# A change to a kernel

A Trainium2 kernel in raw Bass. Each change is traced through the code before it is run; then its result is given, and at the end why.

## The inputs

From the reference program:

~~~python
D_MODEL = 1024
BATCH = 1
SEQ = 512
DEPTH = 2
HEAD_DIM = 64
N_HEADS_A = D_MODEL // (2 * HEAD_DIM)
N_HEADS_B = D_MODEL // (2 * HEAD_DIM)
N_HEADS_C = D_MODEL // (2 * HEAD_DIM)
A_WIDTH = N_HEADS_A * HEAD_DIM
B_WIDTH = N_HEADS_B * HEAD_DIM
HYB_IN = 3 * A_WIDTH + 3 * B_WIDTH + N_HEADS_B
DIFF_QK = 2 * N_HEADS_C * HEAD_DIM
DIFF_V = N_HEADS_C * 2 * HEAD_DIM
D_FF = 2816
CONV_WIDTH = 3
ROPE_THETA = 10000.0
DILATED_PATTERNS = ((128, 1), (512, 4), (2048, 16))
BLOCK_Q = 128
NORM_EPS = 1e-6
SUBLN_EPS = 1e-5
N_EVEN = (DEPTH + 1) // 2
N_ODD = DEPTH // 2
D_MIX = D_MODEL
W_CONV = D_MIX // 4
W_GLA = D_MIX // 4
W_MLA = D_MIX // 4
W_CFM = D_MIX // 4
SC_WIDTH = 3
GLA_HEADS = 4
GLA_DV = W_GLA // GLA_HEADS
GLA_DK = GLA_DV // 2
GLA_LOWRANK = 16
GLA_TAU = 16.0
GLA_CHUNK = 64
MLA_HEADS = 4
MLA_V_DIM = W_MLA // MLA_HEADS
MLA_NOPE = 64
MLA_ROPE = 32
MLA_Q_RANK = 256
MLA_KV_RANK = 128
ROPE_BASE = 10000.0
Q_BLOCK = 128
CFM_WIDTH = 31
FFN_CONV_WIDTH = 3
def setup_inputs(seed=0):
    out = dict(first_inputs(seed))
    for name, value in second_inputs(seed + 1).items():
        if name != "x":
            out[name + "_2"] = value
    return out
def setup_inputs(seed=0):
    import zlib
    import numpy as np
    out = dict(_drawn_inputs(seed))
    spreads = {}
    factors = {'diff_subln': 3.844,
     'ffn_conv_b': 6.098,
     'b_gla_a_2': 8.0,
     'g_gla_head_2': 8.0,
     'g_mla_q_2': 8.0,
     'g_mla_kv_2': 7.305,
     'g_cfm_ln_2': 8.0,
     'b_cfm_ln_2': 8.0,
     'g_branch_2': 5.26}
    for name, (base, spread) in spreads.items():
        noise = np.random.default_rng([zlib.crc32(name.encode()), seed]).standard_normal(out[name].shape)
        drawn = base * np.exp(spread * noise) if base else spread * noise
        out[name] = __import__('jax').numpy.asarray(drawn.astype(out[name].dtype))
    for name, factor in factors.items():
        out[name] = (out[name] * factor).astype(out[name].dtype)
    return out
~~~

## The kernel

This version passes the check below. Parts that the changes do not touch are left out, as marked.

~~~python
import math
from contextlib import ExitStack
import concourse.bass as bass
from concourse import mybir
import numpy as np
F32 = mybir.dt.float32
F32R = mybir.dt.float32r
I32 = mybir.dt.int32
U8 = mybir.dt.uint8
ALU = mybir.AluOpType
ACT = mybir.ActivationFunctionType
P = 128
T = 512
NB = T // P
D = 1024
KD = D // P
FF = 2816
FC = FF // P
HC = FC // 2
DH = 64
# ... lines 21 to 24 left out
NEG, BIG = -1e30, 3e38
W8, W11 = KD * P, HC * P
ROW = 4 * T
ARENA = 21056
PAD = 2
CFM_W = 31
CPAD = CFM_W // 2
GLA_DK, GLA_TAU, RANK = 32, 16.0, 16
# ... lines 33 to 37 left out
KH = KD // 2
GROUPS = [("hyb_in", B1_IN, W8), ("out0a", KD, KH * P), ("out0b", KD, KH * P), *ffn_groups(0),
# ... lines 40 to 42 left out
FIRST = {name: sum(t for _, t, _ in GROUPS[:n]) for n, (name, _, _) in enumerate(GROUPS)}
WIDTH = [w for _, t, w in GROUPS for _ in range(t)]
TILES = len(WIDTH)
(M_GA, M_GATE, M_A, M_GK, M_GQ, M_GV, M_CKV, M_CQ, M_KR, M_SC, M_SH, M_SB, M_GG) = (
    0, 1, 3, 5, 6, 7, 9, 10, 12, 13, 15, 17, 19)
POST_HYB = 0
POST_DIFF = POST_HYB + 8 + 64 + 8
POST_NORM = POST_DIFF + 8 + 32
POST_MIX = POST_NORM + 8
# ... lines 52 to 58 left out
        for name, at in SUMS_BEFORE.items():
# ... lines 60 to 63 left out
MIX_ORDER = mixer_posts()
MIX_POSTS = len(MIX_ORDER)
# ... lines 66 to 69 left out
class Index:
    def __init__(self, n, i=None):
        self.n, self.i, self.slot = n, i, n % 2
    def at(self, k):
        return self.n + k if self.i is None else self.n + k + 2 * self.i
    def turn(self, k=0, by=1):
        v = by * (self.n // 2 + k)
        return v if self.i is None else v + by * self.i
    def after(self, k):
        return Index(self.n + k, self.i)
# ... lines 80 to 82 left out
def wait(eng, sem, value):
    if not isinstance(value, int) or value > 0:
        eng.wait_ge(sem, value)
class Link:
    def __init__(self, eng, sem):
        self.eng, self.sem, self.n, self.i, self.per = eng, sem, 0, None, 0
# ... lines 89 to 100 left out
        self.i, self.per, self.start = i, per, self.n
# ... lines 102 to 106 left out
        self.at, self.n = {}, 0
    def add(self, name, columns):
        self.at[name] = self.n
        self.n += columns
VEC = Vectors()
# ... lines 112 to 129 left out
def allocate(nc, ctx):
    b = Buffers()
    def sb(name, shape, dtype=F32):
        return ctx.enter_context(nc.sbuf_tensor(name, shape, dtype))
    b.vec = sb("vec", [P, VEC.n])
    b.glmask = sb("glmask", [P, GLA_LEVELS, P], U8)
    b.aup = sb("aup", [P, P])
    b.small = sb("small", [P, 16])
    b.lamp = sb("lamp", [P, 4])
# ... lines 139 to 144 stand in the diff
    b.raw = sb("raw", [P, 2, W11])
    b.whi = sb("whi", [P, 2, W11], F32R)
# ... lines 147 to 155 left out
    b.mixed = sb("mixed", [P, 2, T])
    b.acc = sb("acc", [P, T])
    b.sq = sb("sq", [P, 2, T])
    b.rstd = sb("rstd", [P, T])
    b.mean = sb("mean", [P, T])
    b.ntmp = sb("ntmp", [P, 2, T])
    low_at = nc.sbuf_base
    sb("low", [P, 2 * KD * T])
    arena_at = nc.sbuf_base
# ... lines 165 to 169 left out
    def at(region, name, shape, dtype=F32, offset=0):
        n = int(np.prod(shape[1:]))
        limit = size if region == arena_at else 2 * KD * T
        assert offset + n <= limit, (name, offset + n, limit)
        return nc.alloc_sbuf_tensor_at(name, shape, dtype, offset=region + 4 * offset), (offset + n + 7) // 8 * 8
# ... lines 175 to 179 left out
    b.conv_up, n = at(arena_at, "conv_up", [P, T], F32, n)
    b.silu, n = at(arena_at, "silu", [P, T], F32, n)
# ... lines 182 to 187 stand in the diff
    b.probs, n = at(arena_at, "probs", [P, 6, T], F32, n)
    b.pt, n = at(arena_at, "pt", [P, 2, NB, T], F32, n)
    b.vst, n = at(arena_at, "vst", [P, 2, T], F32, n)
    b.negc, n = at(arena_at, "negc", [P, T], F32, n)
    b.mx, mx = at(arena_at, "mx", [P, MIX_IN, T])
# ... lines 193 to 200 left out
    b.G, b.X, b.S, b.O = (ctx.enter_context(nc.psum_tensor(f"bank_{x}", [P, 2, T], F32)) for x in "GXSO")
    def sem(name):
        return ctx.enter_context(nc.semaphore(name))
# ... lines 204 to 210 left out
    b.mix_w_in = sem("mix_w_in")
    b.stored = sem("stored")
    b.half_free = sem("half_free")
# ... lines 214 to 217 left out
    b.gemm_done = sem("gemm_done")
    b.evacuated = sem("evacuated")
# ... lines 220 to 223 left out
    b.sum_done = sem("sum_done")
    b.rstd_ready = sem("rstd_ready")
# ... lines 226 to 232 stand in the diff
    b.shifted = sem("shifted")
    b.shift_squared = sem("shift_squared")
    b.shift_summed = sem("shift_summed")
    b.first_moment = sem("first_moment")
    b.second_moment = sem("second_moment")
# ... lines 238 to 243 left out
    b.nlo_ready = sem("nlo_ready")
    b.resid_squared = sem("resid_squared")
    b.resid_summed = sem("resid_summed")
    b.conv_done = sem("conv_done")
    b.silu_done = sem("silu_done")
    b.prod_done = sem("prod_done")
# ... lines 250 to 299 left out
    b.loaded = [sem(f"loaded{k}") for k in range(2)]
# ... lines 301 to 307 left out
def v_(b, name, n=0):
    o = VEC.at[name] + n
    return b.vec[:, o:o + 1] if isinstance(o, int) else b.vec[:, bass.ds(o, 1)]
def group_tiles(name):
    return FIRST[name], next(t for n, t, _ in GROUPS if n == name)
def load_tile(sp, b, g, weights, m, width):
    wait(sp, b.lo_ready, g.at(-1))
    sp.dma_start(b.raw[:, g.slot, 0:width], weights[m]).then_inc(b.loaded[g.slot], 16)
X_LOADS = 4
EARLY_TILES = 8
GAINS = VEC.at["conv_w0"]
SQUARE = CONST.at["ident"]
def load_start(sp, b, weights, x, const, vec, lam, glmask, pos):
    def tile(m):
        load_tile(sp, b, Index(m), weights, m, W8)
    per = KD // X_LOADS
# ... lines 324 to 347 left out
def turn_halves(sp, b, a, n):
# ... lines 349 to 360 left out
    half = DH // 2
# ... lines 362 to 364 left out
def load_inputs(sp, b, a, names, weights):
    done = EARLY_TILES if a.n == 0 else 0
    for m in range(done, len(a.tiles) + TURN_LAG):
        if m >= TURN_LAG:
            turn_halves(sp, b, a, m - TURN_LAG)
        name, at = (names[0], m) if m < len(a.tiles) else (names[1], m - len(a.tiles))
        load_tile(sp, b, Index(FIRST[name] + at), weights[name], at, WIDTH[FIRST[name]])
TURN_LAG = 4
# ... lines 373 to 378 stand in the diff
    if (tiles - done) % 2:
        load_tile(sp, b, Index(g0 + tiles - 1), weights, tiles - 1, width)
def split_lo(pool, b, g, width):
    pool.wait_ge(b.hi_ready, g.at(1))
    wait(pool, b.gemm_done, g.at(-1))
    pool.tensor_tensor(b.wlo[:, g.slot, 0:width], b.raw[:, g.slot, 0:width], b.whi[:, g.slot, 0:width],
                       ALU.subtract).then_inc(b.lo_ready, 1)
def split_lo_dve(dve, b, g):
    width = WIDTH[g.n]
# ... lines 388 to 390 left out
def split_lo_group(pool, b, name):
    g0, tiles = group_tiles(name)
# ... lines 393 to 396 left out
    width, done = WIDTH[g0], 0
    if g0 == 0:
        pool.wait_ge(b.lo_ready, 2)
        done = 2
# ... lines 401 to 422 stand in the diff
                       ALU.subtract).then_inc(b.half_lo, 1)
    pool.wait_ge(b.hi_ready, g.n + 1)
# ... lines 425 to 431 stand in the diff
def ramp_second_hi(act, b, g):
    act.wait_ge(b.gemm_done, g.n - 1)
    act.activation(b.whi[:, g.slot, HALF:W8], b.raw[:, g.slot, HALF:W8], ACT.Copy).then_inc(b.hi_ready, 1)
def split_hi(act, b, g, width=None):
    if width is None:
        if g.n >= TILES:
            return
        width = WIDTH[g.n]
    act.wait_ge(b.loaded[g.slot], g.turn(1, 16) if g.i is None else 16 * (g.n // 2 + 1) + 16 * g.i)
    wait(act, b.gemm_done, g.at(-1))
    act.activation(b.whi[:, g.slot, 0:width], b.raw[:, g.slot, 0:width], ACT.Copy).then_inc(b.hi_ready, 1)
def take(act, b, g, dst, scale=1.0, lead=True, width=None, ramp=False):
    act.wait_ge(b.gemm_done, g.at(1))
    act.activation(dst, b.G[:, g.slot, :], ACT.Copy, scale=scale).then_inc(b.evacuated, 1)
    if ramp:
        ramp_second_hi(act, b, g.after(2))
    elif lead:
        split_hi(act, b, g.after(2), width)
# ... lines 450 to 456 stand in the diff
    out = b.G[:, g.slot, :]
    for k in part or range(pieces):
        if ready is not None:
            ready(k)
        w = slice(k * P, (k + 1) * P)
# ... lines 462 to 471 stand in the diff
    def ready(k):
        if q is not None and k == KH:
            norm_sum(pe, b, q)
        pe.wait_ge(b.nlo_ready, nlo + k + 1)
# ... lines 476 to 482 stand in the diff
            gemm(pe, b, Index(g0), b.n_hi, b.n_lo, KD, None, range(k, k + 1), half=(k == KH - 1))
# ... lines 484 to 490 stand in the diff
    between()
    pe.wait_ge(b.lo_ready, g.at(1))
    gemm(pe, b, g, b.n_hi, b.n_lo, KD, None, range(KH, KD))
def norm_sum(pe, b, q):
    pe.wait_ge(b.acc_ready, q + 1)
    if q == 0:
        pe.matmul(b.S[:, 0, :], b.k["ones"], b.acc[:, :], start=True, stop=True).then_inc(b.sum_done, 1)
# ... lines 498 to 516 left out
class Norm:
    def __init__(self, n, group, gain, bias, nhi, split=True):
        self.n, self.g0, self.gain, self.bias, self.nhi, self.split = n, FIRST[group], gain, bias, nhi, split
        self.narrow, self.plain = group.startswith("out"), n == 0
        self.ramp = RAMPS[n] if split else None
        self.names = NARROW_ADDS if self.narrow else WIDE_ADDS
# ... lines 523 to 528 stand in the diff
         Norm(2, "down2b", "ln2_g0", "ln2_b0", 72), Norm(3, "out3b", "ln1_g1", "ln1_b1", 88),
         Norm(4, "down3b", "ln2_g1", "ln2_b1", 96, False)]
def square_at(b, x, k):
# ... lines 532 to 579 stand in the diff
        act.wait_ge(b.evacuated, x.g0 + m + 1)
        if m >= 2:
# ... lines 582 to 590 stand in the diff
        act.wait_ge(b.shifted, 8 * x.n + k + 1)
        if k >= 5:
# ... lines 593 to 598 stand in the diff
    act.activation(b.acc[:, :], b.O[:, 0, :], ACT.Square, scale=1.0 / D).then_inc(b.moment_squared, 1)
    act.wait_ge(b.variance_ready, n + 1)
    act.activation(b.rstd[:, :], b.rstd[:, :], ACT.Ln, bias=b.zero if x.plain else b.eps2).then_inc(b.scale_ready, 1)
    act.wait_ge(b.scale_ready, 2 * n + 1)
    act.activation(b.rstd[:, :], b.rstd[:, :], ACT.Exp, scale=-0.5).then_inc(b.scale_ready, 1)
    def biased(k):
# ... lines 605 to 616 stand in the diff
        ramp_first_hi(act, b, x.ramp)
        biased(KD - 2)
        biased(KD - 1)
def norm_tile_dve(dve, b, x, m):
    n, h = x.n, [b.h[:, k, :] for k in range(KD)]
    def add(dst, one, two, name, before=None, shifted=0, squared=0):
# ... lines 623 to 631 left out
    if m == 1:
        if x.plain:
            dve.wait_ge(b.gained, 2)
        dve.wait_ge(b.evacuated, x.g0 + 2)
        dve.tensor_tensor(b.acc[:, :], h[0], h[1], ALU.add).then_inc(b.part_ready, 1)
    if x.plain and 1 <= m < KD - 1:
        dve.wait_ge(b.plain_squared, m + 1)
# ... lines 639 to 650 stand in the diff
        add(total, total, b.sq[:, 0], "q1", squared=2)
    if x.narrow and m == 5:
# ... lines 653 to 665 left out
    if not x.narrow and m == 6:
        add(acc, acc, h[5], "d5", "d4", shifted=6)
# ... lines 668 to 673 stand in the diff
    def centre(k):
        dve.scalar_tensor_tensor(h[k], b.O[:, 0, :], -1.0 / D, h[k], ALU.mult, ALU.add).then_inc(b.centred, 1)
    def low(k):
        dve.wait_ge(b.nhi_ready, x.nhi + k + 1)
        dve.scalar_tensor_tensor(b.n_lo[:, k, :], h[k], v_(b, x.bias, k), b.n_hi[:, k, :], ALU.add,
                                 ALU.subtract).then_inc(b.nlo_ready, 1)
    dve.wait_ge(b.first_moment, n + 1)
# ... lines 681 to 685 left out
    dve.wait_ge(b.second_moment, n + 1)
    variance = dve.scalar_tensor_tensor(b.rstd[:, :], b.S[:, 1, :], 1.0 / D, b.acc[:, :], ALU.mult, ALU.subtract)
    if x.plain:
        variance.then_inc(b.plain_summed, 1)
        dve.wait_ge(b.plain_summed, 8)
        variance = dve.tensor_tensor(b.rstd[:, :], b.rstd[:, :], b.mixed[:, 1], ALU.add)
    variance.then_inc(b.variance_ready, 1)
# ... lines 693 to 705 stand in the diff
    g0, tiles = group_tiles(name)
    gemm(pe, b, Index(g0), hi, lo, pieces, ready)
    gemm(pe, b, Index(g0 + 1), hi, lo, pieces)
    for i, g, g_next in pairs(pe, g0 + 2, tiles - 2):
        gemm(pe, b, g, hi, lo, pieces)
        gemm(pe, b, g_next, hi, lo, pieces)
def products_act(act, b, name, gain=None):
    g0, tiles = group_tiles(name)
    width = WIDTH[g0]
# ... lines 715 to 723 left out
    for i, g, g_next in pairs(act, g0, tiles - 2):
# ... lines 725 to 729 left out
    g0, tiles = group_tiles(name)
    for i, g, g_next in pairs(dve, g0, tiles):
# ... lines 732 to 736 left out
    g0, tiles = group_tiles(name)
# ... lines 738 to 752 left out
def ffn_up_pe(pe, b, name, nlo, q):
    g0, tiles = group_tiles(name)
    done = 2
# ... lines 756 to 763 stand in the diff
        gemm_n(pe, b, g)
        gemm_n(pe, b, g_next)
# ... lines 766 to 772 stand in the diff
            act.wait_ge(b.conv_done, c + 1)
            act.activation(b.silu[:, :], b.conv[:, :], ACT.Silu).then_inc(b.silu_done, 1)
# ... lines 775 to 793 stand in the diff
    def convolve(dst, src, w, c, bias):
# ... lines 795 to 803 left out
    with dve.Fori(0, passes) as i:
# ... lines 805 to 813 left out
        up = b.up[:, PAD:PAD + T]
        if up_w:
            link(convolve(b.conv_up, b.up, up_w, c, None))
            up = b.conv_up[:, :]
# ... lines 818 to 823 left out
def ffn_pe(pe, b, f, nlo, q=None, norm=None):
    for half, tag in enumerate("ab"):
        ffn_up_pe(pe, b, f"up{f}{tag}", nlo, None if half else q)
        c0 = FC * f + HC * half
        ready = lambda k: pe.wait_ge(b.act_lo, c0 + k + 1)
        if half and norm:
            norm_products_pe(pe, b, norm, b.a_hi, b.a_lo, HC, ready)
        else:
            products_pe(pe, b, f"down{f}{tag}", b.a_hi, b.a_lo, HC, ready)
def ffn_act(act, b, f, gain=None, norm=None):
    for half, tag in enumerate("ab"):
        ffn_up_act(act, b, f"up{f}{tag}", FC * f + HC * half)
        if half and norm:
            for m in range(KD):
                norm_tile_act(act, b, norm, m)
            norm_end_act(act, b, norm)
        else:
            products_act(act, b, f"down{f}{tag}", gain if half else None)
def ffn_dve(dve, b, link, f, gain=None, nhi=0, norm=None):
# ... lines 843 to 846 left out
    for half, tag in enumerate("ab"):
# ... lines 848 to 858 left out
def transpose_pe(pe, b, g, p, src):
    pe.wait_ge(b.evacuated, g.at(1))
    wait(pe, b.x_free[p.slot], p.turn())
    for j in range(NB):
        mm = pe.transpose(b.X[:, p.slot, j * P:(j + 1) * P], src[:, j * P:(j + 1) * P], b.k["ident"])
# ... lines 864 to 912 left out
    link(act.activation(forget(b, 3), forget(b, 2), ACT.Exp, scale=-1.0))
    act.activation(forget(b, 3), forget(b, 3), ACT.Ln, bias=b.one[0:8]).then_inc(b.fox, 1)
# ... lines 915 to 923 left out
def input_gemm_pe(pe, b, a, n, part=None):
# ... lines 925 to 957 left out
    for n, part in a.parts.get(step, ()):
# ... lines 959 to 984 left out
    for at, (n, k) in enumerate((n, k) for n in range(lead, len(tiles)) for k in range(KD)):
        step = at // slices
# ... lines 987 to 1048 left out
    for step in range(a.steps):
# ... lines 1050 to 1080 left out
    for step in range(a.steps):
# ... lines 1082 to 1102 left out
def attention_dve(dve, b, a, link, on_out, also=lambda step: None):
    for step in range(a.steps):
# ... lines 1105 to 1138 left out
        self.n, self.at, self.nlo = n, at, (8, 32)[n]
        self.a, self.b = FIRST[f"out{n}a"], FIRST[f"out{n}b"]
        self.gain, self.squares, self.sums, self.gained = f"ffn_norm{n}", n * KD, n * (KD - 1), (16, 40)[n]
# ... lines 1142 to 1149 left out
        self.g0 = FIRST["hyb_in"]
        plan_inputs(self, HYB_TILES, 4, 6, 4)
        order = []
        for step in range(self.steps):
# ... lines 1154 to 1169 left out
    def tile(self, o):
        return o + (0 if o < 4 else 4)
# ... lines 1172 to 1175 left out
ATT_HYB = HybridPairs(POST_HYB)
# ... lines 1177 to 1182 left out
        self.g0 = FIRST["diff_in"]
        plan_inputs(self, DIFF_TILES, 4, 6, 8)
        order = []
        for step in range(self.steps):
# ... lines 1187 to 1203 left out
ATT_DIFF = DifferentialHeads(POST_DIFF)
# ... lines 1205 to 1218 left out
        mm = pe.matmul(b.S[:, x, 0:a.keys(i)], q, k, start=True, stop=True)
# ... lines 1220 to 1251 left out
    for step in range(a.steps):
# ... lines 1253 to 1276 left out
    for i, g, g_next in pairs(pe, x.b + 2, KD - 2):
# ... lines 1278 to 1281 left out
    for step in range(a.steps):
# ... lines 1283 to 1324 left out
    for step in range(a.steps):
# ... lines 1326 to 1416 left out
        mm = pe.matmul(b.S[:, x, 0:a.keys(i)], b.qk[rows, h, i * P:(i + 1) * P], b.qk[rows, KD + h, 0:a.keys(i)],
                       start=True, stop=True)
# ... lines 1419 to 1424 left out
        mm = pe.matmul(b.O[:, h % 2, j * P:T], b.v[:, j, h * P:(h + 1) * P], b.pt[:, h % 2, j, j * P:T], start=(j == 0),
                       stop=(j == NB - 1), skip_group_check=True)
# ... lines 1427 to 1433 left out
        mm = pe.transpose(b.X[:, p.slot, j * P:(j + 1) * P], b.probs[:, a.small(t, 0), j * P:(j + 1) * P], b.k["ident"])
# ... lines 1435 to 1442 left out
    for step in range(a.steps):
# ... lines 1444 to 1462 left out
    for step in range(a.steps):
# ... lines 1464 to 1514 left out
    for step in range(a.steps):
# ... lines 1516 to 1566 left out
    for part in TWO_PI:
# ... lines 1568 to 1579 left out
LEVELS = (*FAR, *range(GLA_LEVELS))
# ... lines 1581 to 1583 left out
        for part in range(2 if level == FAR[1] else 1):
# ... lines 1585 to 1587 left out
SCAN = scan_uses()
SCAN_ACT = sum(u[3] == "act" for u in SCAN)
SCAN_DVE = len(SCAN) - SCAN_ACT
# ... lines 1591 to 1602 left out
def scan_scores_pe(pe, b, l, which, part=None):
# ... lines 1604 to 1609 left out
        turn = LEVELS.index(which)
        pe.wait_ge(b.g_op, l * len(LEVELS) + turn + 1)
        k, q = (decayed(b, turn)[:, d, :] for d in range(2))
    for first in range(uses[0], uses[-1] + 1, 4):
        part = SCAN[first][2]
# ... lines 1615 to 1631 left out
def scan_copy_act(act, b, l, which, only=None):
    for n in scan_range(which):
        if only is not None and SCAN[n][2] != only:
            continue
        level, h, part, who = SCAN[n]
        act.wait_ge(b.g_score, l * len(SCAN) + n + 1)
        at = h * NB * T
# ... lines 1639 to 1656 left out
def scan_decays_dve(dve, b, link, l, turn):
    half = 2 ** LEVELS[turn]
# ... lines 1659 to 1673 left out
    act.activation(x, x, ACT.Exp, scale=1.0 / GLA_TAU).then_inc(b.g_exp, 1)
# ... lines 1675 to 1679 left out
        at = h * NB * T
# ... lines 1681 to 1689 left out
def free_bank(pe, b, p):
    wait(pe, b.x_free[p.slot], p.turn())
def taken_out(eng, b, p):
    eng.wait_ge(b.x_free[p.slot], p.turn(1))
def ones_pe(pe, b, p, ones, tiles):
    free_bank(pe, b, p)
    for n, x in enumerate(tiles):
        mm = pe.matmul(b.X[:, p.slot, :], b.k[ones], x, start=(n == 0), stop=(n == len(tiles) - 1))
# ... lines 1698 to 1700 left out
MLA_SCALE = (MLA_NOPE + MLA_ROPE) ** -0.5
ATT_MLA = [Attention(2 + l, 4, 1, False, 2, [x_at(l, "ATT", u).n for u in range(16)]) for l in range(LAYERS)]
BRANCHES = ((0, M_SB), (1, M_GK), (3, M_A), (2, M_GV))
SCAN_TILE = 7
LATE_TILES = 19
MIX_OUT_STEP = 14
TAPS = (9, 3, 3, 1, 1, 1, 1, 1, 1, 1, 3, 4)
def mixer_pe(pe, b, l):
# ... lines 1709 to 1724 stand in the diff
        between()
        gemm(pe, b, Index(g0 + m), b.n_hi, b.n_lo, KD, None, range(KH, KD))
    def scores_same():
        pe.wait_ge(b.evacuated, g0 + M_GQ + 1)
# ... lines 1729 to 1731 left out
    for turn, level in enumerate(LEVELS):
# ... lines 1733 to 1754 left out
    for m in UQ_ORDER:
        p = x_at(l, "UQ", m)
        free_bank(pe, b, p)
        for k in range(2):
            mm = pe.matmul(b.X[:, p.slot, :], b.uq[:, k, m * P:(m + 1) * P], b.mx[:, M_CQ + k, :], start=(k == 0),
# ... lines 1760 to 1767 left out
    for pair in range(2):
        for j in range(NB):
            for h in (2 * pair, 2 * pair + 1):
                rows, at = slice(DH * (h % 2), DH * (h % 2) + DH), (h * NB + j) * T
                mm = pe.matmul(b.O[rows, pair, :], b.mx[:, M_GV + pair, j * P + DH * (h % 2):j * P + DH * (h % 2) + DH],
# ... lines 1773 to 1782 left out
    def also(step):
# ... lines 1784 to 1792 left out
        for name, at in SUMS_BEFORE.items():
# ... lines 1794 to 1801 left out
            elif name == "HEAD":
                for j in range(2):
                    pe.wait_ge(b.head_sq, 2 * l + j + 1)
                    ones_pe(pe, b, x_at(l, "HEAD", j), "ones64", [b.mixed[:, j, :]])
# ... lines 1806 to 1821 stand in the diff
def mixer_pool(pool, b, l):
# ... lines 1823 to 1832 stand in the diff
                pool.wait_ge(b.evacuated, g0 + M_GQ + 1)
            x = decayed(b, turn)
            pool.tensor_tensor(x, x, b.mx[:, M_GK:M_GQ + 1, :], ALU.mult).then_inc(b.g_op, 1)
def mixer_act(act, b, link, l, mixw):
    g0 = FIRST[f"mix_in{l}"]
    if l:
        act.wait_ge(b.headed, HEADS0[3])
    act.dma_start(b.uq[:, :, :], mixw[l, :, 0:6 * P].rearrange("p (k m) -> p k m", k=2)).then_inc(b.mix_w_in, 16)
    act.dma_start(b.ukv[:, :], mixw[l, :, 6 * P:10 * P]).then_inc(b.mix_w_in, 16)
    act.dma_start(b.aup[:, :], mixw[l, :, 10 * P:11 * P]).then_inc(b.mix_w_in, 16)
    exp_and_ln(act)
# ... lines 1844 to 1853 stand in the diff
        act.activation(b.gate_in[:, d, :], b.X[:, p.slot, :], ACT.Identity, bias=v_(b, f"gla_b{l}", d)).then_inc(b.x_free[p.slot], 1)
    x = b.gate_in[:, 2:4, :]
# ... lines 1856 to 1862 stand in the diff
        act.activation(y, y, ACT.Sigmoid).then_inc(b.sigmoided, 1)
# ... lines 1864 to 1871 left out
    for turn, level in enumerate(LEVELS):
# ... lines 1873 to 1903 left out
    for m in UQ_ORDER:
        p = x_at(l, "UQ", m)
        act.wait_ge(b.posted, p.at(1))
        if m < 2:
            act.activation(b.mla_q[0:MLA_NOPE, 2 * m, :], b.X[0:MLA_NOPE, p.slot, :], ACT.Copy, scale=MLA_SCALE)
            act.activation(b.mla_q[0:MLA_NOPE, 2 * m + 1, :], b.X[MLA_NOPE:, p.slot, :], ACT.Copy,
                           scale=MLA_SCALE).then_inc(b.x_free[p.slot], 1)
# ... lines 1911 to 1977 left out
    done, count = {0: (b.y_a, l + 1), 1: (b.y_b, 2 * (l + 1)), 3: (b.y_d, 2 * (l + 1)), 2: (b.out_taken, 2 + 2 * l)}[number]
# ... lines 1979 to 2031 left out
    g0 = FIRST[f"mix_in{l}"]
# ... lines 2033 to 2048 left out
    for turn in range(4):
        scan_decays_dve(dve, b, link, l, turn)
    def taps(turn):
        first = sum(TAPS[:turn])
# ... lines 2053 to 2073 left out
    for turn, level in enumerate(LEVELS):
# ... lines 2075 to 2084 left out
    for n, (tile, gain, rs) in enumerate(((M_CKV, f"g_kv{l}", b.rstd), (M_CQ, f"g_q{l}", b.mean), (M_CQ + 1, f"g_q{l}", b.mean))):
# ... lines 2086 to 2105 left out
        y, shifted = b.mx[:, M_SC + j, :], b.cpad[:, j, CPAD - 1 + k:CPAD - 1 + k + T]
# ... lines 2107 to 2115 left out
        if step in (1, 2, 3):
# ... lines 2117 to 2142 left out
        for n, (scale, low) in enumerate(((8, 10), (10, 12), (16, 18))):
# ... lines 2144 to 2188 left out
def program(nc, x, const, vec, glmask, lam, mixw, pos, weights, out):
    with ExitStack() as ctx:
# ... lines 2191 to 2193 left out
        def _(sp):
            load_start(sp, b, weights["hyb_in"], x, const, vec, lam, glmask, pos)
            for name, _, _ in GROUPS:
                if name.endswith("_in") and name[0] in "hd":
                    a, after = (ATT_HYB, "out0a") if name == "hyb_in" else (ATT_DIFF, "out1a")
# ... lines 2199 to 2227 left out
        def _(act):
# ... lines 2229 to 2238 left out
            rms_scale_act(act, b, link, 2)
            diff_in_act(act, b)
            diff_attention_act(act, b, link)
            out_second_act(act, b, OUT_DIFF)
            rms_scale_act(act, b, link, 3)
            ffn_act(act, b, 1, norm=NORMS[0])
            for l in range(LAYERS):
                mixer_act(act, b, link, l, mixw)
                mix_out_act(act, b, l)
                ffn_act(act, b, 2 + l, norm=NORMS[2 * l + 2])
        @block.vector
        def _(dve):
            link = Link(dve, b.dve_order)
            start_dve(dve, b, link)
            dve.wait_ge(b.rstd_ready, 1)
# ... lines 2254 to 2271 left out
def constant_columns():
# ... lines 2273 to 2285 left out
    rot, width = np.zeros((P, P)), MLA_ROPE
    for o in range(P):
        first = o % width < width // 2
# ... lines 2289 to 2308 left out
def ffn_arrays(n, up, down):
    gate_up = up.reshape(D, 2, FC, P).transpose(0, 2, 1, 3).reshape(D, 2 * FF)
# ... lines 2311 to 2343 left out
    width = 512
# ... lines 2345 to 2365 left out
        aup = np.zeros((P, P), np.float32)
# ... lines 2367 to 2383 left out
~~~

## The check

Each version is built for the chip and then run in the instruction-level simulator with its race detector on. The run must end, and the outputs must be finite and agree with the reference within bounds. A version can fail by a data race, a semaphore race, a deadlock, NaN or inf, wrong values, a read of memory that it has not written, or a refusal by the build. The simulator fills memory that was never written with NaN and refuses most reads of bytes that still belong to an earlier tile.

## Change 1, to the kernel above

~~~diff
--- before.py
+++ after.py
@@ -139,6 +139,7 @@
     b.den = sb("den", [P, 6])
     b.rden = sb("rden", [P, 6])
     b.nmax = sb("nmax", [P, 6])
+    b.wcol = sb("wcol", [P, 4])
     start = (nc.sbuf_base + 31) // 32 * 32
     sb("pad", [P, -start % ROW // 4])
     b.h = sb("h", [P, KD, T])
@@ -182,6 +183,8 @@
     b.prod, n = at(arena_at, "prod", [P, T], F32, n)
     b.gate, n = at(arena_at, "gate", [P, T + 2 * PAD], F32, n)
     b.up, n = at(arena_at, "up", [P, T + 2 * PAD], F32, n)
+    b.early_ffn = [at(arena_at, f"early_ffn{x}", [P, KD, T], F32R, o)[0] for x, o in enumerate((2 * T, (HC + 2) * T))]
+    b.early_mix = [at(arena_at, f"early_mix{x}", [P, KD, T], F32R, (2 * HC + KD * x) * T)[0] for x in range(2)]
     b.heads, _ = at(arena_at, "heads", [P, 16, T], F32R)
     b.qk, n = at(arena_at, "qk", [P, 16, T])
     b.v, n = at(arena_at, "v", [P, NB, D], F32, n)
@@ -226,7 +229,11 @@
     b.h_ready = sem("h_ready")
     b.part_ready = sem("part_ready")
     b.part_summed = sem("part_summed")
-    b.shift_ready = sem("shift_ready")
+    b.early_hi = sem("early_hi")
+    b.early_lo = sem("early_lo")
+    b.early_tmp = sem("early_tmp")
+    b.w_summed = sem("w_summed")
+    b.w_taken = sem("w_taken")
     b.plain_squared = sem("plain_squared")
     b.plain_summed = sem("plain_summed")
     b.gained = sem("gained")
@@ -373,6 +380,12 @@
 def load_group(sp, b, name, weights, done=0):
     g0, tiles = group_tiles(name)
     width = WIDTH[g0]
+    if name in RAMPS:
+        done = 2 * EARLY
+        for m in range(done):
+            if m >= EARLY:
+                sp.wait_ge(b.w_summed, EARLY * RAMPS.index(name) + m - EARLY + 1)
+            load_tile(sp, b, Index(g0 + m), weights, m, width)
     for i, g, g_next in pairs(sp, g0 + done, tiles - done):
         load_tile(sp, b, g, weights, 2 * i + done, width)
         load_tile(sp, b, g_next, weights, 2 * i + done + 1, width)
@@ -401,22 +414,28 @@
     if name == "diff_in":
         tiles = DVE_SPLITS - g0
     if name in RAMPS:
-        done = 3
-        pool.wait_ge(b.shifted, 8 * RAMPS.index(name) + 8)
-        for m in range(2):
-            split_lo(pool, b, Index(g0 + m), width)
-        ramp_lo(pool, b, name)
+        done = 2 * EARLY + 1
+        for m in range(done):
+            early_split_lo(pool, b, name, m)
     for i, g, g_next in pairs(pool, g0 + done, tiles - done):
         split_lo(pool, b, g, width)
         split_lo(pool, b, g_next, width)
     if (tiles - done) % 2:
         split_lo(pool, b, Index(g0 + tiles - 1), width)
 RAMPS = ("mix_in0", "up2a", "mix_in1", "up3a")
+EARLY = 2
 HALF = W8 // 2
 TRAIL = 2
+def early_split_lo(pool, b, name, m):
+    if m == 1:
+        pool.wait_ge(b.shifted, 8 * RAMPS.index(name) + 8)
+    if m == 2 * EARLY:
+        ramp_lo(pool, b, name)
+    else:
+        split_lo(pool, b, Index(FIRST[name] + m), W8)
 def ramp_lo(pool, b, name):
     n = RAMPS.index(name)
-    g = Index(FIRST[name] + 2)
+    g = Index(FIRST[name] + 2 * EARLY)
     pool.wait_ge(b.half_hi, n + 1)
     pool.wait_ge(b.nlo_ready, NORMS[n].nhi + KD)
     pool.tensor_tensor(b.wlo[:, g.slot, 0:HALF], b.raw[:, g.slot, 0:HALF], b.whi[:, g.slot, 0:HALF],
@@ -425,7 +444,7 @@
     pool.tensor_tensor(b.wlo[:, g.slot, HALF:W8], b.raw[:, g.slot, HALF:W8], b.whi[:, g.slot, HALF:W8],
                        ALU.subtract).then_inc(b.lo_ready, 1)
 def ramp_first_hi(act, b, name):
-    g = Index(FIRST[name] + 2)
+    g = Index(FIRST[name] + 2 * EARLY)
     act.wait_ge(b.loaded[g.slot], 16 * (g.n // 2 + 1))
     act.wait_ge(b.half_free, RAMPS.index(name) + 1)
     act.activation(b.whi[:, g.slot, 0:HALF], b.raw[:, g.slot, 0:HALF], ACT.Copy).then_inc(b.half_hi, 1)
@@ -450,7 +469,7 @@
 def take_scaled(dve, b, g, dst, scale=1.0):
     dve.wait_ge(b.gemm_done, g.at(1))
     dve.scalar_tensor_tensor(dst, b.G[:, g.slot, :], float(scale), b.rstd[:, :], ALU.mult, ALU.mult).then_inc(b.evacuated, 1)
-def gemm(pe, b, g, hi, lo, pieces, ready=None, part=None, hi_at=0, lo_at=0, half=False, start=True):
+def gemm(pe, b, g, hi, lo, pieces, ready=None, part=None, hi_at=0, lo_at=0, half=False, start=True, after=None):
     if start and (part is None or part[0] == 0):
         pe.wait_ge(b.lo_ready, g.at(1))
         wait(pe, b.evacuated, g.at(-1))
@@ -462,10 +481,12 @@
         pe.matmul(out, b.whi[:, g.slot, w], hi[:, hi_at + k, :], start=(k == 0), stop=False)
         pe.matmul(out, b.whi[:, g.slot, w], lo[:, lo_at + k, :], start=False, stop=False)
         mm = pe.matmul(out, b.wlo[:, g.slot, w], hi[:, hi_at + k, :], start=False, stop=(k == pieces - 1))
-    if half:
-        mm.then_inc(b.half_free, 1)
-    if part is None or part[-1] == pieces - 1:
-        mm.then_inc(b.gemm_done, 1)
+        if half:
+            mm.then_inc(b.half_free, 1)
+        if k == pieces - 1:
+            mm.then_inc(b.gemm_done, 1)
+        if after is not None:
+            after(k)
 def gemm_n(pe, b, g):
     gemm(pe, b, g, b.n_hi, b.n_lo, KD)
 def first_gemms_n(pe, b, g0, nlo, q=None):
@@ -476,7 +497,7 @@
     gemm(pe, b, Index(g0), b.n_hi, b.n_lo, KD, ready)
     gemm_n(pe, b, Index(g0 + 1))
 def ramp_gemms_n(pe, b, name, nlo):
-    g0 = FIRST[name]
+    g0 = FIRST[name] + EARLY
     for k in range(KD + TRAIL):
         if k < KD:
             pe.wait_ge(b.nlo_ready, nlo + k + 1)
@@ -484,7 +505,7 @@
         if k >= TRAIL:
             gemm(pe, b, Index(g0 + 1), b.n_hi, b.n_lo, KD, None, range(k - TRAIL, k - TRAIL + 1))
 def ramp_next_n(pe, b, name, between=lambda: None):
-    g = Index(FIRST[name] + 2)
+    g = Index(FIRST[name] + 2 * EARLY)
     pe.wait_ge(b.half_lo, RAMPS.index(name) + 1)
     wait(pe, b.evacuated, g.at(-1))
     gemm(pe, b, g, b.n_hi, b.n_lo, KD, None, range(KH), start=False)
@@ -523,6 +544,19 @@
         self.before = (n // 2 + n % 2) * len(WIDE_ADDS) + n // 2 * len(NARROW_ADDS)
         self.shifts = {3: (0, 1, 2), 4: (3, 4)} if self.narrow else {3: (0, 1, 2, 3), 4: (4,)}
         self.shifts |= {5: (5,), 6: (6,), 7: (7,)}
+        self.lows = {4: (0,), 5: (1, 2), 6: (3,)} if self.narrow else {4: (0, 1, 2, 3), 5: (4,), 6: (5, 6)}
+        self.lows |= {7: range(4 if self.narrow else 7, KD)}
+        self.w_at = Index(POST_MIX + MIX_POSTS * ((n + 1) // 2))
+    def early(self, b):
+        return b.early_ffn if self.narrow else b.early_mix
+    def gain_and_bias(self, b, k):
+        o = VEC.at[self.gain] + k
+        assert VEC.at[self.bias] == VEC.at[self.gain] + KD
+        return b.vec[:, o:o + KD + 1:KD]
+    def first_tile(self, b, j):
+        if self.narrow:
+            return (b.gate, b.up)[j][:, PAD:PAD + T]
+        return b.mx[:, (M_GA, M_GATE)[j], :]
     def added(self, name):
         return self.before + self.names.index(name) + 1
 NORMS = [Norm(0, "down1b", "ln_in_g", "ln_in_b", 48), Norm(1, "out2b", "ln1_g0", "ln1_b0", 64),
@@ -532,48 +566,80 @@
     if x.narrow:
         return (b.mixed[:, 0], b.sq[:, 0], b.ntmp[:, 0], b.sq[:, 1], b.ntmp[:, 1], b.sq[:, 0], b.mixed[:, 1], b.sq[:, 1])[k]
     return (b.mixed[:, 0], b.sq[:, 0], b.sq[:, 1], b.ntmp[:, 0], b.ntmp[:, 1], b.sq[:, 0], b.sq[:, 1], b.ntmp[:, 0])[k]
-def norm_tile_pe(pe, b, x, m):
-    def first(src, start=False):
-        return pe.matmul(b.O[:, 0, :], b.k["ones"], src, start=start, stop=False)
-    def second(src, start=False):
-        return pe.matmul(b.S[:, 1, :], b.k["ones"], src, start=start, stop=False)
+def moment_pe(pe, b, x, which, src, start=False, stop=False):
+    out = (b.O[:, 0, :], b.S[:, 1, :])[which]
+    return pe.matmul(out, b.k["ones"], src, start=start, stop=stop)
+def norm_part_pe(pe, b, x, m):
     if m == 2:
         pe.wait_ge(b.part_ready, x.n + 1)
         pe.matmul(b.S[:, 0, :], b.k["ones"], b.acc[:, :], start=True, stop=True).then_inc(b.part_summed, 1)
     if x.narrow and m == 6:
         pe.wait_ge(b.shift_summed, x.added("q1"))
-        first(b.acc[:, :], True)
-        second(b.mixed[:, 0], True)
-    if m < KD - 1:
+        moment_pe(pe, b, x, 0, b.acc[:, :], True)
+        moment_pe(pe, b, x, 1, b.mixed[:, 0], True)
+def norm_sums_pe(pe, b, x, step):
+    if x.narrow:
+        if step == 0:
+            pe.wait_ge(b.shift_summed, x.added("q3"))
+            moment_pe(pe, b, x, 1, b.ntmp[:, 0])
+            pe.wait_ge(b.shift_summed, x.added("q5"))
+            moment_pe(pe, b, x, 0, b.rstd[:, :])
+        if step == 1:
+            moment_pe(pe, b, x, 1, b.ntmp[:, 1])
+            pe.wait_ge(b.shifted, 8 * x.n + 7)
+            moment_pe(pe, b, x, 0, b.h[:, 6, :])
+        if step == 2:
+            pe.wait_ge(b.shift_squared, 8 * x.n + 7)
+            moment_pe(pe, b, x, 1, b.mixed[:, 1])
+    elif step == 1:
+        if x.plain:
+            pe.wait_ge(b.plain_summed, 6)
+            pe.matmul(b.O[:, 1, :], b.k["ones"], b.mixed[:, 1], start=True, stop=False)
+        pe.wait_ge(b.shift_summed, x.added("q6"))
+        moment_pe(pe, b, x, 0, b.acc[:, :], True)
+        moment_pe(pe, b, x, 1, b.mixed[:, 0], True)
+    if step != 3:
         return
-    if x.plain:
-        pe.wait_ge(b.plain_summed, 6)
-        pe.matmul(b.O[:, 1, :], b.k["ones"], b.mixed[:, 1], start=True, stop=False)
-    if x.narrow:
-        pe.wait_ge(b.shift_summed, x.added("q3"))
-        second(b.ntmp[:, 0])
-        pe.wait_ge(b.shift_summed, x.added("q5"))
-        first(b.rstd[:, :])
-        second(b.ntmp[:, 1])
-        pe.wait_ge(b.shifted, 8 * x.n + 7)
-        first(b.h[:, 6, :])
-        pe.wait_ge(b.shift_squared, 8 * x.n + 7)
-        second(b.mixed[:, 1])
-    else:
-        pe.wait_ge(b.shift_summed, x.added("q6"))
-        first(b.acc[:, :], True)
-        second(b.mixed[:, 0], True)
     if x.plain:
         pe.wait_ge(b.plain_squared, KD)
         pe.matmul(b.O[:, 1, :], b.k["ones"], b.rstd[:, :], start=False, stop=True)
     pe.wait_ge(b.shifted, 8 * x.n + 8)
-    pe.matmul(b.O[:, 0, :], b.k["ones"], b.h[:, 7, :], start=False, stop=True).then_inc(b.first_moment, 1)
+    moment_pe(pe, b, x, 0, b.h[:, 7, :], stop=True).then_inc(b.first_moment, 1)
     pe.wait_ge(b.shift_squared, 8 * x.n + 8)
-    pe.matmul(b.S[:, 1, :], b.k["ones"], square_at(b, x, 7), start=False, stop=True).then_inc(b.second_moment, 1)
+    moment_pe(pe, b, x, 1, square_at(b, x, 7), stop=True).then_inc(b.second_moment, 1)
+def gain_sums_pe(pe, b, x, j, part):
+    g = Index(FIRST[x.ramp] + j)
+    for k in part:
+        if k == 0:
+            pe.wait_ge(b.loaded[g.slot], g.turn(1, 16))
+            if j == 0:
+                free_bank(pe, b, x.w_at)
+                wait(pe, b.w_taken, x.n)
+        mm = pe.matmul(b.X[:, x.w_at.slot, 2 * j:2 * j + 2], b.raw[:, g.slot, k * P:(k + 1) * P], x.gain_and_bias(b, k),
+                       start=(k == 0), stop=(k == KD - 1))
+        if k == KD - 1:
+            mm.then_inc(b.w_summed, 1)
+def last_product_after(pe, b, x, pieces):
+    per = -(-KD // pieces)
+    return lambda k: gain_sums_pe(pe, b, x, 0, range(min(KD, k * per), min(KD, (k + 1) * per)))
+def early_pe(pe, b, x):
+    g0, (hi, lo) = FIRST[x.ramp], x.early(b)
+    def after(k):
+        gain_sums_pe(pe, b, x, 1, range(k, k + 1))
+        norm_sums_pe(pe, b, x, k)
+    gemm(pe, b, Index(g0), hi, lo, KD, lambda k: pe.wait_ge(b.early_lo, KD * x.n + k + 1), after=after)
+    gemm(pe, b, Index(g0 + 1), hi, lo, KD)
 def norm_products_pe(pe, b, x, hi, lo, pieces, ready):
     for m in range(KD):
-        gemm(pe, b, Index(x.g0 + m), hi, lo, pieces, ready if m == 0 else None)
-        norm_tile_pe(pe, b, x, m)
+        last = x.split and m == KD - 1
+        gemm(pe, b, Index(x.g0 + m), hi, lo, pieces, ready if m == 0 else None,
+             after=last_product_after(pe, b, x, pieces) if last else None)
+        norm_part_pe(pe, b, x, m)
+    if x.split:
+        early_pe(pe, b, x)
+    else:
+        for step in range(4):
+            norm_sums_pe(pe, b, x, step)
 def norm_tile_act(act, b, x, m):
     split_hi(act, b, Index(x.g0 + m + 2))
     if x.plain:
@@ -582,9 +648,6 @@
             act.wait_ge(b.plain_summed, m - 1)
         act.activation(b.mixed[:, 1] if m == 0 else b.rstd[:, :], b.h[:, m, :], ACT.Square).then_inc(b.plain_squared, 1)
         act.activation(b.h[:, m, :], b.h[:, m, :], ACT.Copy, scale=v_(b, "final_norm", m)).then_inc(b.gained, 1)
-    if m == 2:
-        act.wait_ge(b.part_summed, x.n + 1)
-        act.activation(b.mean[:, :], b.S[:, 0, :], ACT.Copy, scale=1.0 / (2 * P)).then_inc(b.shift_ready, 1)
     if m == KD - 1:
         exp_and_ln(act)
     for k in x.shifts.get(m, ()):
@@ -593,6 +656,9 @@
             free = {5: "q1", 6: "q1", 7: "q3"} if x.narrow else {5: "q1", 6: "q2", 7: "q3"}
             act.wait_ge(b.shift_summed, x.added(free[k]))
         act.activation(square_at(b, x, k), b.h[:, k, :], ACT.Square).then_inc(b.shift_squared, 1)
+        if x.split:
+            act.activation(x.early(b)[0][:, k, :], b.h[:, k, :], ACT.Copy, scale=v_(b, x.gain, k)).then_inc(b.early_hi, 1)
+EARLY_SPLITS = (0, 2)
 def norm_end_act(act, b, x):
     n = x.n
     act.wait_ge(b.first_moment, n + 1)
@@ -605,12 +671,17 @@
         if x.split:
             act.wait_ge(b.nlo_ready, x.nhi + k + 1)
         act.activation(b.h[:, k, :], b.h[:, k, :], ACT.Identity, bias=v_(b, x.bias, k)).then_inc(b.h_ready, 1)
+    if x.split:
+        act.wait_ge(b.w_summed, EARLY * (n + 1))
+        act.activation(b.wcol[:, :], b.X[:, x.w_at.slot, 0:2 * EARLY], ACT.Copy).then_inc(b.w_taken, 1)
     for k in range(KD):
         act.wait_ge(b.normed, 8 * n + k + 1)
         if x.split:
             act.activation(b.n_hi[:, k, :], b.h[:, k, :], ACT.Identity, bias=v_(b, x.bias, k)).then_inc(b.nhi_ready, 1)
             if k >= 2:
                 biased(k - 2)
+            if k in EARLY_SPLITS:
+                split_hi(act, b, Index(FIRST[x.ramp] + EARLY + EARLY_SPLITS.index(k)))
         else:
             biased(k)
     if x.split:
@@ -639,12 +710,12 @@
         wait(dve, b.plain_summed, m - 1)
         dve.tensor_tensor(b.mixed[:, 1], b.mixed[:, 1], b.rstd[:, :], ALU.add).then_inc(b.plain_summed, 1)
     if m == 3:
-        dve.wait_ge(b.shift_ready, n + 1)
+        dve.wait_ge(b.part_summed, n + 1)
     for k in x.shifts.get(m, ()):
         if x.plain:
             dve.wait_ge(b.gained, k + 1)
         dve.wait_ge(b.evacuated, x.g0 + k + 1)
-        dve.tensor_tensor(h[k], h[k], b.mean[:, :], ALU.subtract).then_inc(b.shifted, 1)
+        dve.scalar_tensor_tensor(h[k], b.S[:, 0, :], -1.0 / (2 * P), h[k], ALU.mult, ALU.add).then_inc(b.shifted, 1)
     acc, total = b.acc[:, :], b.mixed[:, 0]
     if x.narrow and m == 4:
         add(acc, h[2], h[3], "d3", shifted=4)
@@ -668,6 +739,11 @@
         add(acc, acc, h[6], "d6", "d5", shifted=7)
         add(total, total, square_at(b, x, 5), "q5", "q4", squared=6)
         add(total, total, square_at(b, x, 6), "q6", "q5", squared=7)
+    if x.split:
+        for k in x.lows.get(m, ()):
+            dve.wait_ge(b.early_hi, KD * n + k + 1)
+            dve.scalar_tensor_tensor(x.early(b)[1][:, k, :], h[k], v_(b, x.gain, k), x.early(b)[0][:, k, :], ALU.mult,
+                                     ALU.subtract).then_inc(b.early_lo, 1)
 AHEAD = (1, 4)
 def norm_end_dve(dve, b, x):
     n, h = x.n, [b.h[:, k, :] for k in range(KD)]
@@ -693,13 +769,32 @@
     for k in range(*AHEAD):
         centre(k)
     dve.wait_ge(b.scale_ready, 2 * n + 2)
+    if x.split:
+        dve.scalar_tensor_tensor(b.mean[:, :], b.O[:, 0, :], -1.0 / D, b.rstd[:, :], ALU.mult, ALU.mult).then_inc(b.early_tmp, 1)
+    def early_products(j):
+        g = Index(FIRST[x.ramp] + j)
+        if j == 0:
+            dve.wait_ge(b.w_taken, n + 1)
+            dve.wait_ge(b.early_tmp, 5 * n + 1)
+        dve.tensor_scalar(b.sq[:, j], b.mean[:, :], b.wcol[:, 2 * j:2 * j + 1], b.wcol[:, 2 * j + 1:2 * j + 2], ALU.mult,
+                          ALU.add).then_inc(b.early_tmp, 1)
+        dve.wait_ge(b.gemm_done, g.n + 1)
+        dve.tensor_tensor(x.first_tile(b, j), b.G[:, g.slot, :], b.rstd[:, :], ALU.mult).then_inc(b.early_tmp, 1)
+    def early_take(j):
+        y = x.first_tile(b, j)
+        dve.wait_ge(b.early_tmp, 5 * n + 2 * j + 3)
+        dve.tensor_tensor(y, y, b.sq[:, j], ALU.add).then_inc(b.evacuated, 1)
     for k in range(KD):
         dve.wait_ge(b.centred, 8 * n + k + 1)
         dve.scalar_tensor_tensor(h[k], h[k], v_(b, x.gain, k), b.rstd[:, :], ALU.mult, ALU.mult).then_inc(b.normed, 1)
         if k + AHEAD[1] < KD:
             centre(k + AHEAD[1])
+        if x.split and k in (2, 4):
+            early_take(k // 2 - 1)
         if x.split and k:
             low(k - 1)
+        if x.split and k in (1, 3):
+            early_products(k // 2)
     if x.split:
         low(KD - 1)
 def products_pe(pe, b, name, hi, lo, pieces, ready):
@@ -756,8 +851,8 @@
     if name in RAMPS:
         ramp_gemms_n(pe, b, name, nlo)
         ramp_next_n(pe, b, name)
-        gemm_n(pe, b, Index(g0 + 3))
-        done = 4
+        gemm_n(pe, b, Index(g0 + 2 * EARLY + 1))
+        done = 2 * EARLY + 2
     else:
         first_gemms_n(pe, b, g0, nlo, q)
     for i, g, g_next in pairs(pe, g0 + done, tiles - done):
@@ -766,7 +861,7 @@
 def ffn_up_act(act, b, name, c0):
     g0, tiles = group_tiles(name)
     scaled = c0 < 2 * FC
-    def chunk(g, g_next, c, j, width, width_next, ramp=False):
+    def chunk(g, g_next, c, j, width, width_next, ramp=False, early=False):
         if scaled:
             split_hi(act, b, g.after(2), width)
             split_hi(act, b, g_next.after(2), width_next)
@@ -775,19 +870,24 @@
             act.wait_ge(b.prod_done, c + 1)
             act.activation(b.a_hi[:, j, :], b.prod[:, :], ACT.Copy).then_inc(b.act_hi, 1)
             return
-        wait(act, b.conv_done, c)
-        take(act, b, g, b.gate[:, PAD:PAD + T], width=width, ramp=ramp)
-        wait(act, b.prod_done, c)
-        take(act, b, g_next, b.up[:, PAD:PAD + T], width=width_next)
+        if not early:
+            wait(act, b.conv_done, c)
+            take(act, b, g, b.gate[:, PAD:PAD + T], width=width, ramp=ramp)
+            wait(act, b.prod_done, c)
+            take(act, b, g_next, b.up[:, PAD:PAD + T], width=width_next)
         act.wait_ge(b.conv_done, c + 1)
         act.activation(b.silu[:, :], b.conv[:, :], ACT.Silu).then_inc(b.silu_done, 1)
         act.wait_ge(b.prod_done, c + 1)
         act.activation(b.a_hi[:, j, :], b.prod[:, :], ACT.Copy).then_inc(b.act_hi, 1)
     if not scaled:
         act.wait_ge(b.evacuated, g0)
-    chunk(Index(g0), Index(g0 + 1), c0, 0, W8, W8, name in RAMPS)
-    with act.Fori(0, HC - 2) as i:
-        chunk(Index(g0 + 2, i), Index(g0 + 3, i), c0 + 1 + i, bass.ds(i + 1, 1), W8, W8)
+    chunk(Index(g0), Index(g0 + 1), c0, 0, W8, W8, early=name in RAMPS)
+    done = 1
+    if name in RAMPS:
+        chunk(Index(g0 + 2), Index(g0 + 3), c0 + 1, 1, W8, W8, ramp=True)
+        done = 2
+    with act.Fori(0, HC - 1 - done) as i:
+        chunk(Index(g0 + 2 * done, i), Index(g0 + 2 * done + 1, i), c0 + done + i, bass.ds(i + done, 1), W8, W8)
     chunk(Index(g0 + tiles - 2), Index(g0 + tiles - 1), c0 + HC - 1, HC - 1, None, None)
 def ffn_up_dve(dve, b, link, name, c0, first, taps_at, bias, gate_w, up_w):
     g0, tiles = group_tiles(name)
@@ -1709,16 +1809,18 @@
     g0 = FIRST[f"mix_in{l}"]
     def tile(m):
         gemm_n(pe, b, Index(g0 + m))
-    ramp_gemms_n(pe, b, f"mix_in{l}", 48 + 24 * l)
     def gate_up():
         pe.wait_ge(b.mix_w_in, 48 * (l + 1))
         pe.wait_ge(b.evacuated, g0 + M_GA + 1)
+        pe.wait_ge(b.w_taken, 2 * l + 1)
         for d in range(2):
             p, rows = x_at(l, "AUP", d), slice(32 * d, 32 * d + RANK)
             free_bank(pe, b, p)
             pe.matmul(b.X[:, p.slot, :], b.aup[rows, :], b.mx[rows, M_GA, :], start=True, stop=True).then_inc(b.posted, 1)
-    ramp_next_n(pe, b, f"mix_in{l}", gate_up)
-    for m in range(3, SCAN_TILE):
+    gate_up()
+    ramp_gemms_n(pe, b, f"mix_in{l}", 48 + 24 * l)
+    ramp_next_n(pe, b, f"mix_in{l}")
+    for m in range(2 * EARLY + 1, SCAN_TILE):
         tile(m)
     def tile_around(m, between):
         gemm(pe, b, Index(g0 + m), b.n_hi, b.n_lo, KD, None, range(KH))
@@ -1806,16 +1908,19 @@
             else:
                 branch_sum_pe(pe, b, l, int(name[-1]))
     attention_pe(pe, b, ATT_MLA[l], bank_taken, also)
+    x = NORMS[2 * l + 1]
     for part in (range(KH // 2), range(KH // 2, KH)):
         for m in range(2):
             mix_out_pe(pe, b, l, "b", m, part)
     for m in range(2, KD):
-        mix_out_pe(pe, b, l, "b", m, range(KH))
-        norm_tile_pe(pe, b, NORMS[2 * l + 1], m)
-def mix_out_pe(pe, b, l, half, m, part):
+        mix_out_pe(pe, b, l, "b", m, range(KH), last_product_after(pe, b, x, KH) if m == KD - 1 else None)
+        norm_part_pe(pe, b, x, m)
+    early_pe(pe, b, x)
+def mix_out_pe(pe, b, l, half, m, part, after=None):
     at = KH * (half == "b")
     gemm(pe, b, Index(FIRST[f"out{2 + l}{half}"] + m), b.n_hi, b.n_lo, KH,
-         (lambda k: pe.wait_ge(b.nlo_ready, 56 + 24 * l + at + k + 1)) if m == 0 else None, part, at, at)
+         (lambda k: pe.wait_ge(b.nlo_ready, 56 + 24 * l + at + k + 1)) if m == 0 else None, part, at, at,
+         after=after)
 def branch_sum_pe(pe, b, l, n):
     pe.wait_ge(b.br_sq, 8 * l + 2 * n + 2)
     ones_pe(pe, b, x_at(l, f"BRANCH{n}"), "ones", [b.sq[:, 0, :], b.sq[:, 1, :]])
@@ -1823,10 +1928,7 @@
     g0 = FIRST[f"mix_in{l}"]
     for m in range(MIX_IN):
         turn = m - SCAN_TILE
-        if m == 2:
-            ramp_lo(pool, b, f"mix_in{l}")
-        else:
-            split_lo(pool, b, Index(g0 + m), W8)
+        early_split_lo(pool, b, f"mix_in{l}", m)
         if 0 <= turn < len(LEVELS):
             pool.wait_ge(b.g_exp, l * len(LEVELS) + turn + 1)
             if turn == 0:
@@ -1844,10 +1946,9 @@
     def tile(m):
         if m == M_SB:
             act.wait_ge(b.g_score, len(SCAN) * (l + 1))
-        take(act, b, Index(g0 + m), b.mx[:, m, :], GLA_DK ** -0.5 if m == M_GQ else 1.0, ramp=m == 0)
-    act.wait_ge(b.evacuated, g0)
-    tile(0)
-    tile(1)
+        take(act, b, Index(g0 + m), b.mx[:, m, :], GLA_DK ** -0.5 if m == M_GQ else 1.0, ramp=m == EARLY)
+    act.wait_ge(b.evacuated, g0 + EARLY)
+    tile(2)
     for d in range(2):
         p = x_at(l, "AUP", d)
         act.wait_ge(b.posted, p.at(1))
@@ -1856,7 +1957,6 @@
     act.wait_ge(b.gate_abs, l + 1)
     link(act.activation(x, x, ACT.Exp, scale=-1.0))
     act.activation(x, x, ACT.Ln, bias=b.one).then_inc(b.gate_log, 1)
-    tile(2)
     act.wait_ge(b.evacuated, g0 + M_GATE + 2)
     for j in range(2):
         y = b.mx[:, M_GATE + j, :]
~~~

### Trace

1. Inventory, in diff order.
 - New SBUF `wcol` [P,4], with arena views `early_ffn` at 2T and 13T and `early_mix` at 22T and 30T.
 - `shift_ready` goes; five semaphores arrive: `early_hi`, `early_lo`, `early_tmp`, `w_summed`, `w_taken`.
 - `load_group` loads four tiles singly; `split_lo_group` does five; the half-tile ramp moves from tile g0+2 to g0+4.
 - `gemm` moves its increments inside the loop and adds `after`.
 - `Norm` gains `lows`, `w_at` and helpers. PE moment sums are spread over the first early product, and gain sums go to bank X.
 - ACT drops the mean copy and adds early hi copies, `wcol` and two `split_hi`. DVE shifts from S[:,0], makes the lows, and finishes tiles g0 and g0+1.
 - FFN and mixer sequences skip their own takes of those two tiles.

2. Do the arena views overlap live data? With HC=11, the offsets match a_hi at 0..11T and a_lo at 11T..22T. `early_ffn` covers 2T..10T and 13T..21T, so chunks j=0 and j=1 write 0..2T and 11T..13T outside it. Chunk j=2 follows ACT's take of g0+2, which waits `gemm_done` g0+3, after both early products. `early_mix` covers 22T..38T; the limit is 21056/512 = 41.1T. The last down product reads below 22T. mx rows 0 and 1 are overwritten only after `first_moment`, which PE issues after that product. No live overlap is visible.

3. Is the algebra right? PE forms W^T(g·h), and `gain_sums_pe` forms W^T g and W^T b. The slice `o:o + KD + 1:KD` picks columns o and o+8, guarded by the assert. DVE has mean = -O/D·rstd, sq[:,j] = mean·wcol[2j] + wcol[2j+1], and adds G·rstd. That equals W^T(g(h-mean)rstd + b). The new shift, `-1.0 / (2 * P)` times S plus h, matches the former mean subtraction.

4. Is bank X safe? j=0 writes columns 0:2 and j=1 writes 2:4. The second start clears accumulate bits, not data, as the Trainium skill's PSUM page says, and j=0 is complete by then. `w_at` for n=0,1,2,3 is POST_MIX plus 0, 1, 1, 2 times MIX_POSTS: positions before mixer 0, after it, before mixer 1, after it. `free_bank` waits for older users and `wait(pe, b.w_taken, x.n)` for the previous sums. AUP waits `w_taken` 2l+1: 1 for n=0, 3 for n=2. ACT has read the columns before reuse.

5. Can raw be overwritten under the gain sums? Tile g0+2 waits `w_summed` 2n+1 and g0+3 waits 2n+2, besides `lo_ready`. With pieces=11, per=1 and k=0..7 each do one slice; with pieces=4, per=2. The increment comes at the eighth slice. This closes.

6. Splits and ramp. ACT's hi order is g0 and g0+1 at m=6,7; g0+2 at k=0 and g0+3 at k=2 of norm end; halves of g0+4; g0+5 in the take of g0+3. Pool runs m=0..3 then `ramp_lo`. SP needs `lo_ready` g0+3 for tile 4. `half_free` comes from tile g0+2, the same slot as g0+4. For 22 FFN tiles, Pool has 17 left: eight pairs and one tail. ACT does 2+8+1 = 11 chunks.

7. Could norm end deadlock? PE step 3 follows k=3 of tile g0. Wide lows 0..3 come at m=4, after ACT's m=3 copies. Narrow lows 0, 1..2, 3 come at m=4, 5, 6, whose hi copies are at ACT m=3 and m=4. `first_moment` therefore does not require DVE to be in norm end. ACT takes `wcol` after `w_summed` 2(n+1), reached within tile g0. DVE uses it at k=1, takes g0 at k=2 and g0+1 at k=4. PE's g0+3 starts after nlo 3 and needs `evacuated` g0+2, DVE k=4. At that point DVE needs nhi only through 3, whose ACT waits do not require g0+3's product. No cycle appears. Wide m=6 lows need `early_hi` 7, for which ACT k=6 first waits q2; the place of q2 is in omitted lines, so no failure follows from the printed code.

8. Are DVE's dependent steps waited on? Per norm, `early_tmp` is 1 after mean, 2 and 3 after j=0, 4 and 5 after j=1. Takes wait 5n+3 and 5n+5; products wait 5n+1. `centre` overwrites h only after m=7 lows waited for all eight hi copies, so ACT's reads have ended. Moment sources: narrow ntmp, rstd and mixed[:,1] have no printed writer between their sums and the delayed reads, and acc is rewritten by ACT only after `first_moment`.

9. PSUM access. DVE reads S[:,0] while the moment writes use S[:,1], another bank. `part_summed` orders the first read. G slots are rewritten only after `evacuated`, which follows the `early_tmp` wait. `scalar_tensor_tensor` has one PSUM and one SBUF tensor, so the VectorE limit of one PSUM tensor input in the skill's PSUM page holds.

10. Mixed incrementers of `evacuated`: DVE supplies g0+1 and g0+2 after waiting for x.g0+8. ACT's next take follows all eight `normed`, later than DVE k=4, and the mixer adds `wait_ge(b.evacuated, g0 + EARLY)`. The count keeps tile order. PE `gate_up` waits for g0+1 before reading mx row M_GA.

11. Gate and up: DVE writes only PAD..PAD+T. The zeroing of pads is in omitted lines; nothing printed says that it touches the middle. `wcol` adds 16 bytes ahead of a rounding pad.

12. Forecast: the riskiest new access is the gain sum in bank X beside the AUP posts, closed by `pe.wait_ge(b.w_taken, 2 * l + 1)`. The printed waits form a complete order, so a pass is expected, with residual risk in the omitted placement of q2 and of the pad writes.

Verdict before the run: it passes the check (chance of passing: 77 in 100).

### Result

The version deadlocked.

~~~text
DeadlockException: Deadlock detected!
simulate(): machine quiescent with 8 timeline(s) still parked — deadlock:
  Core 0: ACT waits for PE, PE waits for ACT.
  The program has branches, so an instruction said to be still to come may never run.
  Core 0: ACT is stuck at I-11562 (Activation, kernel.py:450): half_free (Sem112) is 0 and must be >= 1. PE I-5947 (Matmult, kernel.py:483) would add 1, but comes 20 instructions after I-5920, where PE is stuck; 3 more instructions would add to it.
  Core 0: PE is stuck at I-5920 (EventSemaphore, just before kernel.py:1819): mix_w_in (Sem110) is 0 and must be >= 48. ACT I-11567 (DMACopy, kernel.py:1942) would add 16, but comes 3 instructions after I-11562, where ACT is stuck; 5 more instructions would add to it.
  Core 0: DVE is stuck at I-14925 (EventSemaphore, just before kernel.py:2139): x_free0 (Sem206) is 64 and must be >= 65. ACT I-11577 (Activation, kernel.py:1955) would add 1, but comes 10 instructions after I-11562, where ACT is stuck; 40 more instructions would add to it.
  Core 0: SP is stuck at I-17237 (FusedRegOps, just before kernel.py:322): lo_ready (Sem116) is 205 and must be >= 206. PL I-1426 (TensorTensor, kernel.py:444) would add 1, but comes 2 instructions after I-1423, where PL is stuck; 73 more instructions would add to it.
  Core 0: PL is stuck at I-1423 (EventSemaphore, just before kernel.py:441): half_hi (Sem113) is 0 and must be >= 1. ACT I-11562 (Activation, kernel.py:450) would add 1, but ACT is s
~~~

## Trying a fix

ACT stands in `ramp_first_hi`, where `half_free` is 0 and must be >= 1. PE would raise it in `ramp_gemms_n`, but the change put `gate_up()` ahead of that call, and `gate_up` waits for `mix_w_in` >= 48. Those 48 come from the three `act.dma_start` calls of `mixer_act`, which ACT reaches only after `norm_end_act` and its `ramp_first_hi`. That closes the PE-ACT circle. DVE's `x_free0` (64 of 65), SP's `lo_ready` (205 of 206) and PL's `half_hi` (0 of 1) are held up behind ACT; PL's line is cut short. A repair has to put the `half_free` product before the weight wait. Passing `gate_up` as `between` again does so for both mixers. Moving the DMAs earlier would also disturb the wait for `headed` in layer 1.

~~~diff
--- before.py
+++ after.py
@@ -1818,7 +1818,6 @@
             free_bank(pe, b, p)
             pe.matmul(b.X[:, p.slot, :], b.aup[rows, :], b.mx[rows, M_GA, :], start=True, stop=True).then_inc(b.posted, 1)
-    gate_up()
     ramp_gemms_n(pe, b, f"mix_in{l}", 48 + 24 * l)
-    ramp_next_n(pe, b, f"mix_in{l}")
+    ramp_next_n(pe, b, f"mix_in{l}", gate_up)
     for m in range(2 * EARLY + 1, SCAN_TILE):
         tile(m)
~~~

PE now raises `half_free` before it waits for `mix_w_in`, so ACT can leave the norm and issue the loads. ACT runs `tile(2)` before its AUP wait, which supplies the `evacuated` count and the second hi half that tile g0+4 needs. The order of bank X posts and all counts stay the same, and `w_taken` still guards the gain sums. The narrow norms and their arena views have not yet been run, so a hidden second fault is the main risk. Chance of passing: 77 in 100.

The patched version passed the check.

The run confirms that placing the `half_free` product before the weight wait ends the deadlock, and no second fault showed; the patched version was not run on a chip. The patch cures the fault. It gives up posting the gates ahead of the products of tiles g0+2 and g0+3. The words "A repair has to" are too strong, because issuing the loads ahead of ACT's `half_free` wait would also break this circle. The remark about `headed` does not rule that out: `act.wait_ge(b.headed, HEADS0[3])` stands directly before the loads on ACT and could be moved along with them. Whether that is safe in layer 1 rests on the lines that raise `headed`, which are left out.

## Why change 1 failed

The rule comes from the code: each engine meets its waits in program order, so a wait must not sit ahead of the work that lets its producer advance. Before the change `gate_up` was the `between` of `ramp_next_n`, after `ramp_gemms_n`, which protected these lines.

The Trainium skill's page "Debugging Trainium Hangs" names an unsatisfiable set of semaphore waits as a cause of hangs, so a chip would be expected to hang too; not run.

The trace in hindsight. Step 7 went wrong with "No cycle appears": it tested the DVE, ACT and early-product edges but treated PE as going straight from `early_pe` to `ramp_gemms_n`. Step 4 met the AUP posts and checked only `w_taken`; step 10 checked only `evacuated`. No step traced the first wait in `gate_up`, `mix_w_in`, although the diff prints it and shows the call moved ahead of the ramp. Step 12's "The printed waits form a complete order" assumed that its producer was already free.

The kernel prints the three `then_inc(b.mix_w_in, 16)` lines in `mixer_act`, the program calls `ffn_act(act, b, 1, norm=NORMS[0])` before it, and `norm_end_act` calls `ramp_first_hi(act, b, x.ramp)`, whose `half_free` wait the diff shows. Those lines were enough to find the cycle before any run.

Step 6 listed the `half_free` producer, tile g0+2, without asking what now precedes it on PE. The gain sum in bank X, named in step 12 as the riskiest new access, was not the fault; the patched version passes with it unchanged.

To carry over. When a block moves earlier on one engine, take every wait it contains, find the producer's place in its own engine's program, and check that nothing before that place needs work the moved block now precedes.
